# A change to a kernel

A Trainium2 kernel in Tile for eight cores. Each change is traced through the code before it is run; then its result is given, and at the end why.

## The inputs

From the reference program:

~~~python
D_MODEL = 1024
BATCH = 1
SEQ = 1024
DEPTH = 1
CONV_CH = D_MODEL
CONV_WIDTH = 31
RET_HEADS = 4
RET_QK_DIM = 256
RET_V_DIM = 512
RET_QK = RET_HEADS * RET_QK_DIM
RET_V = RET_HEADS * RET_V_DIM
RET_CHUNK = 128
ROPE_BASE = 10000.0
NORM_EPS = 1e-6
LN_EPS = 1e-5
SPLIT_SIZES = (
    CONV_CH,
    CONV_CH,
    CONV_CH,
    RET_QK,
    RET_QK,
    RET_V,
    RET_V,
    D_MODEL,
    D_MODEL,
)
IN_COLS = int(sum(SPLIT_SIZES))
SPLIT_POINTS = tuple(int(s) for s in np.cumsum(SPLIT_SIZES)[:-1])
kernel_name = "hybrid_conformer_conv_retention_gated_block"
_first_inputs = setup_float32
_narrow_inputs = setup_float32
~~~

The reference program's inputs, by name, type and shape, before any split over the cores:

~~~text
x: bfloat16 [1, 1024, 1024]
norm_gain: bfloat16 [1, 1024]
w_in: bfloat16 [1, 1024, 11264]
conv_dw_w: bfloat16 [1, 31, 1024]
conv_dw_b: bfloat16 [1, 1024]
conv_ln_g: bfloat16 [1, 1024]
conv_ln_b: bfloat16 [1, 1024]
w_conv_proj: bfloat16 [1, 1024, 1024]
ret_gn_g: bfloat16 [1, 2048]
w_ret_proj: bfloat16 [1, 2048, 1024]
w_out: bfloat16 [1, 1024, 1024]
final_gain: bfloat16 [1024]
~~~

## The kernel

This version passes the check below.

~~~python
import numpy as np
import ml_dtypes
from concourse import bass, mybir
from concourse.kernels.custom_comms.operand import get_peer_info
from concourse.libnrt import ArmIdentity
F32 = mybir.dt.float32
BF16 = mybir.dt.bfloat16
ACT = mybir.ActivationFunctionType
ALU = mybir.AluOpType
P = 128
N_ARMS = 128
WARM = 26
O_VAL, O_GLU, O_AG, O_Q, O_K, O_V, O_R, O_GA, O_GB = (
    0, 1024, 2048, 3072, 4096, 5120, 7168, 9216, 10240)
def input_shard_spec():
    return {}
def _rope_tables():
    inv = 10000.0 ** (-np.arange(0, 256, 2, dtype=np.float64) / 256)
    t = np.zeros((8, P, 4, 512), np.float64)
    for r in range(8):
        half, head = r // 4, r % 4
        pos = half * 512 + np.arange(512, dtype=np.float64)
        ang = inv[:, None] * pos[None, :]
        lg = np.log1p(-np.exp2(-5.0 - head))
        up, dn = np.exp(lg * pos), np.exp(-lg * pos) / 16.0
        t[r, :, 0] = np.cos(ang) * up
        t[r, :, 1] = np.sin(ang) * up
        t[r, :, 2] = np.cos(ang) * dn
        t[r, :, 3] = np.sin(ang) * dn
    return t.astype(ml_dtypes.bfloat16)
def _const_bf():
    c = np.zeros((P, 128 + 128 + 32 + 8), np.float32)
    c[:, 0:128] = np.eye(128)
    c[:, 128:256] = (np.arange(128)[None, :] >= np.arange(128)[:, None])
    c[:, 256:288] = (np.arange(128)[:, None] % 32 == np.arange(32)[None, :])
    for tau in range(31):
        c[tau, 288 + tau // 4] = 0.5
    return c.astype(ml_dtypes.bfloat16)
def _const_f():
    c = np.zeros((P, 128 + 4 + 8 + 256), np.float32)
    c[:, 0:128] = np.eye(128)
    for tau in range(31):
        c[tau, 128 + tau % 4] = 1.0
    for r in range(8):
        c[:, 132 + r] = r // 4
    c[:, 268:396] = np.arange(128)[:, None] % 32 == np.arange(128)[None, :] % 32
    c[:, 140:268] = np.arange(128)[:, None] % 64 == np.arange(128)[None, :] % 64
    return c
def kernel(tc, ins, outs):
    nc = tc.nc
    x, w_in = ins["x"], ins["w_in"]
    out = outs[0]
    rope_d = nc.inline_tensor(_rope_tables(), name="ropetab")
    cbf_d = nc.inline_tensor(_const_bf(), name="cbf")
    cf_d = nc.inline_tensor(_const_f(), name="cfp")
    u_d = [nc.dram_tensor(f"u_scratch{b}", [P, 544], BF16) for b in range(2)]
    with tc.sbuf_pool(name="sb", bufs=1) as sb, tc.sbuf_pool(name="tmp", bufs=2) as tmp, \
            tc.psum_pool(name="ps", bufs=8) as psp, tc.manual_schedule():
        def T2(name, shape, dt=BF16):
            return sb.tile(shape, dt, name=name, tag="t2", bufs=15)
        def T4(name, shape, dt=BF16):
            return sb.tile(shape, dt, name=name, tag="t4", bufs=7)
        def psum(name="pp", dt=F32, n=512):
            return psp.tile([P, n], dt, name=name, tag="pp")
        cbf = sb.tile([P, 296], BF16, name="cbf")
        cf = sb.tile([P, 396], F32, name="cf")
        ng = sb.tile([8, P], BF16, name="ng")
        vec = sb.tile([18, P], BF16, name="vec")
        nc.scalar.dma_start(cbf[:], cbf_d[:, :])
        nc.scalar.dma_start(cf[:], cf_d[:, :])
        nc.gpsimd.dma_start(ng[:], ins["norm_gain"].rearrange("o (a b) -> (o a) b", a=8))
        sp_pid = nc.sync.partition_id()
        pool_pid = nc.gpsimd.partition_id()
        sp_half, sp_q = sp_pid // 4, sp_pid % 4
        pl_q = pool_pid % 4
        xt = [T2(f"x{t}", [P, 1024]) for t in range(4)]
        wk = T4("wk", [P, 8, 256])
        def xload(t):
            nc.sync.dma_start(xt[t][:], x[0, bass.ds(sp_half * 512 + t * 128, 128), :])
        xload(0)
        xload(1)
        for k0 in (0, 4):
            nc.sync.dma_start(wk[:, k0:k0 + 4, :],
                              w_in[0].rearrange("(k p) c -> p k c", p=P)[:, k0:k0 + 4, bass.ds(sp_q * 256 + O_K, 256)])
        xload(2)
        xload(3)
        xh = sb.tile([32, 1024], BF16, name="xh")
        xo = sb.tile([P, 1024], BF16, name="xo")
        cw = sb.tile([31, 256], BF16, name="cw")
        nc.gpsimd.dma_start(cw[:], ins["conv_dw_w"][0, :, bass.ds(pl_q * 256, 256)])
        cw7 = sb.tile([7, 256], BF16, name="cw7")
        nc.gpsimd.dma_start(cw7[:], ins["conv_dw_w"][0, 24:31, bass.ds(pl_q * 256, 256)])
        nc.gpsimd.dma_start(vec[0:8, :], ins["conv_ln_g"].rearrange("o (a b) -> (o a) b", a=8))
        nc.gpsimd.dma_start(vec[8:16, :], ins["conv_ln_b"].rearrange("o (a b) -> (o a) b", a=8))
        nc.gpsimd.dma_start(vec[16:18, :], ins["conv_dw_b"].rearrange("o (a b) -> (o a) b", b=128)[bass.ds(pl_q * 2, 2), :])
        gnb = sb.tile([P, 512], BF16, name="gnb")
        fg2 = sb.tile([P, 512], BF16, name="fg2")
        fg4 = sb.tile([P, 256], BF16, name="fg4")
        sp_last = [None]
        def after(second, first):
            tc.add_manual_dep(second.ins, first.ins.name,
                              mybir.DependencyInfo(mybir.DependencyClass.Sync, mybir.DependencyReason.DATA),
                              reason="keeps the queue free for the exchange")
        def w8(name):
            return sb.tile([P, 8, 512], BF16, name=name, tag="w8", bufs=9)
        def wload(off, cols, name):
            t = T4(name, [P, 8, 256]) if cols == 256 else w8(name)
            src = w_in[0].rearrange("(k p) c -> p k c", p=P)
            nc.sync.dma_start(t[:], src[:, :, bass.ds(sp_q * cols + off, cols)])
            return t
        def wblock(nm, src, j, k0=0):
            t = w8(f"{nm}{j}{k0}")
            sp_last[0] = nc.sync.dma_start(t[:], src.rearrange("(k p) c -> p k c", p=P)[:, k0:k0 + 8, j * 512:(j + 1) * 512])
            return t
        rope = T4("rope", [P, 4, 512])
        wv = w8("wv")
        for k0 in (0, 4):
            nc.sync.dma_start(wv[:, k0:k0 + 4, :],
                              w_in[0].rearrange("(k p) c -> p k c", p=P)[:, k0:k0 + 4, bass.ds(sp_q * 512 + O_V, 512)])
        nc.sync.dma_start(xh[:], x[0, bass.ds(sp_half * 480, 32), :])
        nc.sync.dma_start(rope[:], rope_d[bass.ds(sp_pid, 1), :, :, :].rearrange("o p a b -> (o p) a b"))
        wglu = wload(O_GLU, 256, "wglu")
        wval = wload(O_VAL, 256, "wval")
        wq = wload(O_Q, 256, "wq")
        for h in range(2):
            nc.sync.dma_start(xo[h * 64:(h + 1) * 64, :], x[0, bass.ds(sp_pid * 64 + 512 * h, 64), :])
        nc.sync.dma_start(gnb[:], ins["ret_gn_g"][0:1, bass.ds(sp_q * 512, 512)].to_broadcast([P, 512]))
        wag = [[wblock("wag", w_in[0][:, O_AG:O_AG + 1024], j)] for j in range(2)]
        wr = wload(O_R, 512, "wr")
        wga = [[wblock("wga", w_in[0][:, O_GA:O_GA + 1024], 0)], [w8("wga10")]]
        ident = cbf[:, 0:128]
        cmask = cbf[:, 128:256]
        dmask = cbf[:, 256:288]
        bsel = cbf[0:31, 288:296]
        identf = cf[:, 0:128]
        ones1 = sb.tile([P, P], BF16, name="ones1")
        nc.vector.memset(ones1[:], 1.0)
        half_m = sb.tile([P, 8], F32, name="halfm")
        nc.vector.memset(half_m[:, 0:8], -0.5)
        ones_col = sb.tile([P, 1], BF16, name="ones_col")
        nc.vector.memset(ones_col[:], 1.0 / 1024)
        ones_bf = sb.tile([P, P], BF16, name="ones_bf")
        nc.vector.memset(ones_bf[:], 1.0 / 1024)
        ones_f = sb.tile([P, P], F32, name="ones_f")
        nc.vector.memset(ones_f[:], 1.0)
        eps_t = sb.tile([P, 1], F32, name="eps_t")
        nc.vector.memset(eps_t[:], 1e-6)
        ident2 = sb.tile([P, P], BF16, name="ident2")
        nc.vector.tensor_add(ident2[:], ident, ident)
        warm = sb.tile([P, 1], F32, name="warm")
        nc.scalar.activation(warm[:], half_m[:, 0:1], ACT.Silu)
        r_recv = sb.tile([P, 2, 512], BF16, name="r_recv")
        nc.vector.memset(r_recv[:], 0.0)
        u_recv = sb.tile([P, 8, 128], BF16, name="u_recv")
        o_recv = sb.tile([P, 8, 256], BF16, name="o_recv")
        f_recv = sb.tile([P, 8, 512], BF16, name="f_recv")
        f_rest = sb.tile([P, 4, 1024], BF16, name="f_rest")
        with tc.collective(replica_groups=[list(range(8))], sems=12,
                           shared_outs=[r_recv[:], u_recv[:], o_recv[:], f_recv[:], f_rest[:]]) as cc:
            s_r, s_u, s_o = cc.sems[0:3]
            s_f0, s_f, s_loc = (cc.sems[3], cc.sems[11]), cc.sems[4:8], cc.sems[8:11]
            def rsqrt(dst, src, eps):
                t = tmp.tile([P, 1], F32, name="rs_t")
                n = src.shape[0]
                nc.gpsimd.tensor_scalar(t[0:n], src, eps, None, op0=ALU.add)
                nc.gpsimd.tensor_tensor(dst, t[0:n], half_m[0:n, 0:1], op=ALU.pow)
            ngc = sb.tile([P, 8], F32, name="ngc")
            vps = psum("vps", BF16, 1024)
            pst = [[psum("tp") for _ in range(2)] for _ in range(2)]
            for _ in range(WARM):
                nc.tensor.matmul(pst[0][0][:, 0:128], ones1[:], ones1[:], start=True, stop=True)
            nc.tensor.transpose(vps[:, 0:8], ng[:], cbf[0:8, 0:8])
            nc.vector.tensor_copy(ngc[:], vps[:, 0:8])
            hT = sb.tile([P, 8, 544], BF16, name="hT")
            hTo = sb.tile([P, 8, 128], BF16, name="hTo")
            ss = sb.tile([P, 16], F32, name="ss")
            rst = sb.tile([P, 8], F32, name="rst")
            diags = []
            jA = T2("jA", [P, 1024])
            jD = T2("jD", [P, 1024])
            def stat_v(src, col, rows=P):
                nc.vector.scalar_tensor_tensor(jD[0:rows, 0:512], src[:, 512:1024], 1.0 / 1024, src[:, 512:1024],
                                               op0=ALU.mult, op1=ALU.mult, accum_out=ss[0:rows, 2 * col + 1:2 * col + 2])
            def stat_s(src, col, rows=P):
                nc.scalar.activation(jA[0:rows, 0:512], src[:, 0:512], ACT.Square, scale=1.0 / 32,
                                     accum_out=ss[0:rows, 2 * col:2 * col + 1])
                t = tmp.tile([P, 1], F32, name="rs_s")
                nc.gpsimd.tensor_scalar(t[0:rows], ss[0:rows, 2 * col:2 * col + 1], ss[0:rows, 2 * col + 1:2 * col + 2], 1e-6,
                                        op0=ALU.add, op1=ALU.add)
                nc.gpsimd.tensor_tensor(rst[0:rows, col:col + 1], t[0:rows], half_m[0:rows, 0:1], op=ALU.pow)
            def stat(src, col, rows=P):
                stat_v(src, col, rows)
                stat_s(src, col, rows)
            def diag(col, rows=P):
                d = sb.tile([P, P], BF16, name=f"diag{col}")
                nc.vector.tensor_scalar(d[0:rows, 0:rows], cbf[0:rows, 0:rows], rst[0:rows, col:col + 1], None, op0=ALU.mult)
                return d
            def x_T(t, tp):
                for hb in range(2):
                    for k4 in range(4):
                        nc.tensor.matmul(tp[hb][:, k4 * 128:(k4 + 1) * 128], xt[t][:, (hb * 4 + k4) * 128:(hb * 4 + k4 + 1) * 128],
                                         ident, start=True, stop=True)
                c = slice(32 + t * 128, 160 + t * 128)
                nc.vector.tensor_tensor(hT[:, 0:4, c], tp[0][:].rearrange("p (k s) -> p k s", k=4),
                                        ngc[:, 0:4].unsqueeze(2).to_broadcast([P, 4, 128]), op=ALU.mult)
                for kt in range(4, 8):
                    nc.scalar.activation(hT[:, kt, c], tp[1][:, (kt - 4) * 128:(kt - 3) * 128], ACT.Copy, scale=ngc[:, kt:kt + 1])
            def k_mm(t, kts):
                c0, n = t * 128, 128
                for kt in kts:
                    for b in range(2):
                        nc.tensor.matmul(kp[b][:, c0:c0 + n], wk[:, kt, b * 128:(b + 1) * 128],
                                         hT[:, kt, 32 + c0:32 + c0 + n], start=kt == 0 and t == 0, stop=kt == 7, skip_group_check=True)
            lo, hi = range(4), range(4, 8)
            x_T(0, pst[0])
            x_T(1, pst[1])
            kp = [psum("proj") for _ in range(2)]
            for kts in (lo, hi):
                for t in (0, 1):
                    k_mm(t, kts)
            stat(xt[0][:], 0)
            stat_v(xt[1][:], 1)
            x_T(2, [psum("tp") for _ in range(2)])
            x_T(3, [psum("tp") for _ in range(2)])
            for t in (2, 3):
                k_mm(t, range(8))
            stat_s(xt[1][:], 1)
            for t in (2, 3):
                stat(xt[t][:], t)
            kraw = T2("raw", [P, 2, 512])
            for b in range(2):
                nc.scalar.copy(kraw[:, b, :], kp[b][:])
            stat(xh[:], 4, 32)
            pidcol = sb.tile([32, 1], F32, name="pidcol")
            nc.gpsimd.tensor_copy(pidcol[:], cf[0:32, bass.ds(pool_pid + 132, 1)])
            nc.gpsimd.tensor_tensor(rst[0:32, 4:5], rst[0:32, 4:5], pidcol[:], op=ALU.mult)
            amat = sb.tile([31, 8, 4, 32], BF16, name="amat")
            for j in range(4):
                nc.gpsimd.tensor_scalar(amat[:, :, j, :], cw[:].rearrange("p (g c) -> p g c", g=8), cf[0:31, 128 + j:129 + j],
                                        None, op0=ALU.mult)
            def proj_T(w, dst):
                for b in range(2):
                    ps = psum("proj")
                    for kt in range(8):
                        nc.tensor.matmul(ps[:], w[:, kt, b * 128:(b + 1) * 128], hT[:, kt, 32:544],
                                         start=kt == 0, stop=kt == 7)
                    nc.scalar.copy(dst[:, b, :], ps[:])
            def rope_apply(raw, ci, dst):
                a = T2("rope_a", [P, 2, 512])
                b = T2("rope_b", [P, 2, 512])
                nc.vector.tensor_mul(a[:], raw[:], rope[:, ci:ci + 1, :].to_broadcast([P, 2, 512]))
                nc.vector.tensor_mul(b[:], raw[:], rope[:, ci + 1:ci + 2, :].to_broadcast([P, 2, 512]))
                nc.vector.tensor_sub(dst[:, 0, :], a[:, 0, :], b[:, 1, :])
                nc.vector.tensor_add(dst[:, 1, :], a[:, 1, :], b[:, 0, :])
            kT = T2("kT", [P, 2, 512])
            v = T4("v", [P, 4, 512], BF16)
            ks = sb.tile([P, 4, 256], BF16, name="ks")
            snap = [T2(f"snap{t}", [P, 2, 512]) for t in range(4)]
            def v_mm(t, ps, kts):
                for kt in kts:
                    nc.tensor.matmul(ps[:], hT[:, kt, 32 + t * 128:32 + (t + 1) * 128], wv[:, kt, :],
                                     start=kt == 0, stop=kt == 7)
            def vproj(t, ps=None):
                if ps is None:
                    ps = psum("vps")
                    v_mm(t, ps, range(8))
                else:
                    v_mm(t, ps, range(4, 8))
                nc.scalar.activation(v[:, t, :], ps[:], ACT.Copy, scale=rst[:, t:t + 1])
            def by_half(widths):
                for arm in tc.SwitchCoreId([mybir.EngineType.PE], n=N_ARMS):
                    yield widths[arm.logical % 8 // 4]
            def state(t):
                def mm(w):
                    for b in range(2):
                        nc.tensor.matmul(ups[b][:, 0:w], ks[:, t, b * 128:(b + 1) * 128], v[:, t, 0:w], start=t == 0, stop=True,
                                         skip_group_check=True)
                if t == 3:
                    for w in by_half((512, 1)):
                        mm(w)
                else:
                    mm(512)
                for b in range(2):
                    if b == 0:
                        nc.scalar.copy(snap[t][:, b, :], ups[b][:])
                    else:
                        nc.vector.tensor_copy(snap[t][:, b, :], ups[b][:])
            vp = [psum("vps") for _ in range(2)]
            for t in range(2):
                v_mm(t, vp[t], range(4))
            vproj(0, vp[0])
            rps = psum("rowf")
            for t in range(4):
                d = diag(t)
                nc.tensor.matmul(rps[:, t * 128:(t + 1) * 128], ones1[:], d[:], start=True, stop=True)
            rbc = sb.tile([P, 544], BF16, name="rbc")
            nc.vector.tensor_copy(rbc[:, 32:544], rps[:])
            nc.vector.tensor_tensor(rope[:, 2:4, :], rope[:, 2:4, :], rbc[:, 32:544].unsqueeze(1).to_broadcast([P, 2, 512]), op=ALU.mult)
            vps = psum("vps", BF16, 1024)
            nc.tensor.transpose(vps[:, 0:18], vec[:], cbf[0:18, 0:18])
            vcol = sb.tile([P, 18], F32, name="vcol")
            for b in range(2):
                nc.tensor.transpose(vps[:, 32 + 8 * b:39 + 8 * b], cw7[:, b * 128:(b + 1) * 128], cbf[0:7, 0:7])
            nc.vector.tensor_copy(vcol[:], vps[:, 0:18])
            wt7 = sb.tile([P, 16], F32, name="wt7")
            nc.vector.tensor_scalar(wt7[:], vps[:, 32:48], 0.5, None, op0=ALU.mult)
            vproj(1, vp[1])
            rope_apply(kraw, 2, kT)
            dh = diag(4, 32)
            hps = psum("hps")
            for kt in range(8):
                nc.tensor.matmul(hps[:, kt * 32:(kt + 1) * 32], xh[:, kt * 128:(kt + 1) * 128], ident[0:32, 0:32],
                                 start=True, stop=True)
            vproj(2)
            stat(xo[:], 5)
            do = diag(5)
            kps = psum("kps", BF16, 1024)
            for t in range(4):
                for b in range(2):
                    nc.tensor.transpose(kps[:, t * 256 + b * 128:t * 256 + (b + 1) * 128], kT[:, b, t * 128:(t + 1) * 128], ident)
            nc.vector.tensor_copy(ks[:].rearrange("p t d -> p (t d)"), kps[:])
            wps = psum("wps")
            for g in range(8):
                nc.tensor.matmul(wps[:, g * 8:(g + 1) * 8], amat[:, g, :, :].rearrange("p j c -> p (j c)"), bsel, start=True, stop=True)
            wcol = sb.tile([P, 64], BF16, name="wcol")
            nc.vector.tensor_copy(wcol[:], wps[:, 0:64])
            nc.tensor.matmul(hps[:, 256:288], ones1[0:32, :], dh[0:32, 0:32], start=True, stop=True)
            nc.vector.tensor_copy(rbc[:, 0:32], hps[:, 256:288])
            nc.vector.tensor_tensor(hT[:, :, 0:32], hps[:, 0:256].rearrange("p (k s) -> p k s", k=8),
                                    ngc[:, 0:8].unsqueeze(2).to_broadcast([P, 8, 32]), op=ALU.mult)
            w4 = T4("w4", [P, 8, 6, 32], BF16)
            for g in range(8):
                nc.gpsimd.tensor_tensor(w4[:, g], wcol[:, g * 8:g * 8 + 6].unsqueeze(2).to_broadcast([P, 6, 32]),
                                        dmask.unsqueeze(1).to_broadcast([P, 6, 32]), op=ALU.mult)
            G = T4("G", [P, 4, 512], BF16)
            acc = T4("acc", [P, 2, 512], F32)
            ups = [psp.tile([P, 512], F32, name=f"ups{i}", tag="pp") for i in range(2)]
            vproj(3)
            u4 = [sb.tile([P, 4, 540], BF16, name=f"u4{b}") for b in range(2)]
            for b in range(2):
                nc.vector.memset(u4[b][96:128, :, 539:540], 0.0)
            wgb0 = w8("wgb0")
            us = []
            for b in range(2):
                u = tmp.tile([P, 544], BF16, name="u")
                us.append(u)
                pg = [psum("pg") for _ in range(2)]
                pv = [psum("pv") for _ in range(2)]
                for w, pp in ((wglu, pg), (wval, pv)):
                    for i in (1, 0):
                        for kt in range(8):
                            nc.tensor.matmul(pp[i][:, 0:272], w[:, kt, b * 128:(b + 1) * 128], hT[:, kt, i * 272:(i + 1) * 272],
                                             start=kt == 0, stop=kt == 7)
                        if b == 0 and w is wglu and i == 1:
                            state(0)
                    if (b, w) != (1, wval):
                        state(1 if b == 0 and w is wglu else 2 if b == 0 else 3)
                rows = [rbc[:, i * 272:(i + 1) * 272] for i in range(2)]
                gs, th = [], []
                for i in range(2):
                    gs.append(tmp.tile([P, 272], F32, name="gs"))
                    nc.vector.tensor_mul(gs[i][:], pg[i][:, 0:272], rows[i])
                    th.append(tmp.tile([P, 272], BF16, name="th"))
                    nc.scalar.activation(th[i][:], gs[i][:], ACT.Tanh, scale=0.5)
                for i in range(2):
                    nc.vector.scalar_tensor_tensor(gs[i][:], th[i][:], 1.0, pv[i][:, 0:272], op0=ALU.add, op1=ALU.mult)
                    nc.vector.tensor_mul(u[:, i * 272:(i + 1) * 272], gs[i][:], rows[i])
                nc.sync.dma_start(u_d[b][:, :], u[:])
                nc.sync.dma_start(wgb0[:, 4 * b:4 * b + 4, :],
                                  w_in[0].rearrange("(k p) c -> p k c", p=P)[:, 4 * b:4 * b + 4, O_GB:O_GB + 512])
                for j in range(4):
                    n = 540 if j < 3 else 539
                    nc.sync.dma_start(u4[b][32 * j:32 * j + 32, :, 0:n],
                                      u_d[b][:, :].rearrange("(g c) s -> c g s", c=32)[:, :, j + 2:j + 2 + n])
            def tap(b, j):
                if j == 0:
                    nc.scalar.activation(acc[:, b], us[b][:, 26:538], ACT.Identity, scale=wt7[:, 8 * b:8 * b + 1], bias=vcol[:, 16 + b:17 + b])
                else:
                    nc.vector.scalar_tensor_tensor(acc[:, b], us[b][:, 26 + j:538 + j], wt7[:, 8 * b + j:8 * b + j + 1], acc[:, b],
                                                   op0=ALU.mult, op1=ALU.add)
            tap(0, 0)
            nc.sync.dma_start(wga[1][0][:], w_in[0].rearrange("(k p) c -> p k c", p=P)[:, :, O_GA + 512:O_GA + 1024])
            wgb = [[wgb0], [wblock("wgb", w_in[0][:, O_GB:O_GB + 1024], 1)]]
            wcp = [[w8("wcp0")]]
            for hb in range(2):
                ops_ = psum("ops")
                for k4 in range(4):
                    kt = hb * 4 + k4
                    nc.tensor.matmul(ops_[:, k4 * 128:(k4 + 1) * 128], xo[:, kt * 128:(kt + 1) * 128], do[:], start=True, stop=True)
                nc.vector.tensor_tensor(hTo[:, hb * 4:hb * 4 + 4, :], ops_[:].rearrange("p (k s) -> p k s", k=4),
                                        ngc[:, hb * 4:hb * 4 + 4].unsqueeze(2).to_broadcast([P, 4, 128]), op=ALU.mult)
            qraw = T2("raw", [P, 2, 512])
            proj_T(wq, qraw)
            qT = T2("qT", [P, 2, 512])
            nc.vector.tensor_tensor(rope[:, 0:2, :], rope[:, 0:2, :], rbc[:, 32:544].unsqueeze(1).to_broadcast([P, 2, 512]), op=ALU.mult)
            tap(0, 1)
            tap(0, 2)
            rope_apply(qraw, 0, qT)
            tap(1, 0)
            for j in range(1, 5):
                tap(1, j)
                tap(0, j + 2)
            for j in (5, 6):
                tap(1, j)
            def proj_own(ws, rhs, kts, mid=None):
                for hb in range(2):
                    ps = psum("own")
                    for b4 in range(4):
                        if mid and (hb, b4) == (0, 2):
                            mid()
                        for kt in range(kts):
                            nc.tensor.matmul(ps[:, b4 * 128:(b4 + 1) * 128], ws[hb][kt // 8][:, kt % 8, b4 * 128:(b4 + 1) * 128], rhs(kt),
                                             start=kt == 0, stop=kt == kts - 1)
                    yield ps
            def gate(ws, func, scale, g, mid=None):
                for hb, ps in enumerate(proj_own(ws, lambda kt: hTo[:, kt, :], 8, mid)):
                    nc.scalar.activation(g[:, hb * 4:hb * 4 + 4, :], ps[:].rearrange("p (k s) -> p k s", k=4), func, scale=scale)
                    yield
            u_send = T2("u_send", [P, 8, 128])
            sag = T2("sag", [P, 8, 128])
            for _ in gate(wag, ACT.Silu, 1.0, sag):
                pass
            for arm in tc.SwitchCoreId([mybir.EngineType.Pool], n=N_ARMS):
                r = arm.logical % 8
                base = arm.logical - r
                if r < 4:
                    dst = ArmIdentity_of(base + r + 4)
                    peer = get_peer_info(arm.pa, dst)
                    cc.remote_dma(r_recv[:], snap[3][:], remote_sem=s_r, pid=peer.peer_pid,
                                  routing_id=peer.peer_routing_id, dma_engine_mask=peer.peer_dma_mask)
                else:
                    src = ArmIdentity_of(base + r - 4)
                    peer = get_peer_info(src, arm.pa)
                    cc.wait_inc(s_r, bin(peer.peer_dma_mask).count("1"), acquire=[r_recv[:]])
            for b in range(2):
                ps = psum("cps")
                for t4 in range(6):
                    for gg in range(4):
                        g = 4 * b + gg
                        nc.tensor.matmul(ps[32 * gg:32 * gg + 32, :], w4[:, g, t4, :], u4[b][:, gg, 4 * t4:4 * t4 + 512],
                                         start=t4 == 0, stop=t4 == 5, tile_position=(0, 32 * gg), skip_group_check=True)
                u_evac = nc.vector.tensor_tensor(u_send[:].rearrange("p r (b s) -> p r b s", b=2)[:, :, b, :],
                                                 ps[:].rearrange("p (r s) -> p r s", r=8),
                                                 acc[:, b].rearrange("p (r s) -> p r s", r=8), op=ALU.add)
            inc_u = cc.remote_dma_broadcast_einops(u_recv[:], u_send[:], remote_sem=s_u, rearrange="R P S F -> S P R F")
            for k0 in (0, 4):
                sp_last[0] = nc.sync.dma_start(wcp[0][0][:, k0:k0 + 4, :], ins["w_conv_proj"][0].rearrange("(k p) c -> p k c", p=P)[:, k0:k0 + 4, 0:512])
            for t in range(3):
                nc.vector.tensor_add(snap[t][:], snap[t][:], r_recv[:])
            after(sp_last[0], u_evac)
            wcp.append([wblock("wcp", ins["w_conv_proj"][0], 1)])
            wrp = [[wblock("wrp", ins["w_ret_proj"][0], j, k0) for k0 in (0, 8)] for j in range(2)]
            wou = [[w8("wou0")]]
            def wou_half(j, k0):
                sp_last[0] = nc.sync.dma_start(wou[j][0][:, k0:k0 + 4, :], ins["w_out"][0].rearrange("(k p) c -> p k c", p=P)
                                               [:, k0:k0 + 4, j * 512:(j + 1) * 512])
            wou_half(0, 0)
            cc.wait_inc(s_u, inc_u, acquire=[u_recv[:]])
            scm = sb.tile([P, 4, P], BF16, name="scm")
            for t in range(4):
                ps = psum("rps")
                for kt in range(8):
                    nc.tensor.matmul(ps[:], hT[:, kt, 32 + t * 128:32 + (t + 1) * 128], wr[:, kt, :],
                                     start=kt == 0, stop=kt == 7)
                    if t == 2 and kt == 1:
                        uv = u_recv[:].rearrange("p (h q) (b s) -> p (q b) h s", h=2, b=2)
                        mps = psum("mps")
                        for cb in range(8):
                            nc.tensor.matmul(mps[:, 0:128].rearrange("p (h s) -> p h s", h=2), ones_bf[:], uv[:, cb], start=cb == 0, stop=cb == 7)
                        mean = sb.tile([P, 128], F32, name="mean")
                        nc.scalar.copy(mean[:], mps[:, 0:128])
                        dT = T2("dT", [P, 8, 128])
                        nc.vector.tensor_tensor(dT[:].rearrange("p k (h s) -> p k h s", h=2), uv,
                                                mean[:].rearrange("p (h s) -> p h s", h=2).unsqueeze(1).to_broadcast([P, 8, 2, 64]), op=ALU.subtract)
                        sq = T2("sq", [P, 8, 128])
                        nc.vector.tensor_mul(sq[:], dT[:], dT[:])
                    if t == 3 and kt == 2:
                        vps2 = psum("vps2")
                        for cb in range(8):
                            nc.tensor.matmul(vps2[:, 0:1], sq[:, cb, :], ones_col[:], start=cb == 0, stop=cb == 7)
                        vsb = sb.tile([P, 1], F32, name="vsb")
                        nc.vector.tensor_copy(vsb[:], vps2[:, 0:1])
                        lr = sb.tile([P, 1], F32, name="lr")
                        rsqrt(lr[:], vsb[:], 1e-5)
                        ldiag = sb.tile([P, P], F32, name="ldiag")
                        nc.vector.tensor_scalar(ldiag[:], identf, lr[:], None, op0=ALU.mult)
                sg = tmp.tile([P, 512], BF16, name="sg")
                nc.scalar.activation(sg[:], ps[:], ACT.Silu, scale=rst[:, t:t + 1])
                nc.vector.tensor_mul(G[:, t, :], sg[:], gnb[:])
                if t == 0:
                    sc = psum("sc")
                    for c in range(4):
                        for b in range(2):
                            nc.tensor.matmul(sc[:, c * 128:(c + 1) * 128], kT[:, b, c * 128:(c + 1) * 128],
                                             qT[:, b, c * 128:(c + 1) * 128], start=b == 0, stop=b == 1)
                    nc.vector.tensor_tensor(scm[:], sc[:].rearrange("p (c s) -> p c s", c=4),
                                            cmask.unsqueeze(1).to_broadcast([P, 4, P]), op=ALU.mult)
            ga = T2("ga", [P, 8, 128])
            uf = T2("uf", [P, 8, 128])
            def ln_end():
                rps2 = psum("rps2")
                nc.tensor.matmul(rps2[:, 0:128], ones_f[:], ldiag[:], start=True, stop=True)
                lrb = sb.tile([P, 128], BF16, name="lrb")
                nc.scalar.copy(lrb[:], rps2[:, 0:128])
                z = T2("z", [P, 8, 128])
                nc.vector.tensor_tensor(z[:], dT[:], lrb[:].unsqueeze(1).to_broadcast([P, 8, 128]), op=ALU.mult)
                for cb in range(8):
                    (nc.vector if cb < 5 else nc.gpsimd).tensor_scalar(z[:, cb, :], z[:, cb, :], vcol[:, cb:1 + cb], vcol[:, 8 + cb:9 + cb],
                                            op0=ALU.mult, op1=ALU.add)
                nc.scalar.activation(uf[:], z[:], ACT.Silu)
            ga_it = gate(wga, ACT.Tanh, 0.5, ga, ln_end)
            next(ga_it)
            next(ga_it)
            o_send = T4("o_send", [P, 8, 256], BF16)
            st8 = sb.tile([P, 4, 2], F32, name="st8")
            rr = sb.tile([P, 4], F32, name="rr")
            rdiag = sb.tile([P, 4, P], BF16, name="rdiag")
            ogs = []
            pos = []
            for c in range(4):
                po = psum("po")
                S = r_recv if c == 0 else snap[c - 1]
                def cross(w):
                    for b in range(2):
                        nc.tensor.matmul(po[:, 0:w], qT[:, b, c * 128:(c + 1) * 128], S[:, b, 0:w], start=b == 0, stop=False,
                                         skip_group_check=True)
                if c == 0:
                    for w in by_half((1, 512)):
                        cross(w)
                else:
                    cross(512)
                nc.tensor.matmul(po[:], scm[:, c, :], v[:, c, :], start=False, stop=True, skip_group_check=True)
                pos.append(po)
            def ret_stat(c):
                bst = tmp.tile([P, 6], F32, name="bst")
                nc.vector.bn_stats(bst[:], pos[c][:])
                nc.vector.bn_aggr(st8[:, c, :], bst[:])
                rsqrt(rr[:, c:c + 1], st8[:, c, 1:2], 1e-5)
            def ret_norm(c):
                og = tmp.tile([P, 512], BF16, name=f"og{c}", bufs=1)
                nc.vector.scalar_tensor_tensor(og[:], pos[c][:], st8[:, c, 0:1], G[:, c, :], op0=ALU.subtract, op1=ALU.mult)
                nc.vector.tensor_scalar(rdiag[:, c, :], ident, rr[:, c:c + 1], None, op0=ALU.mult)
                ogs.append(og)
            for c in (0, 1):
                ret_stat(c)
            for c in range(4):
                ret_norm(c)
                if c < 2:
                    ret_stat(c + 2)
            nc.vector.tensor_mul(uf[:], uf[:], sag[:])
            def ret_out(c):
                pt = psum("pt")
                for e in range(4):
                    nc.tensor.matmul(pt[:, e * 128:(e + 1) * 128], ogs[c][:, e * 128:(e + 1) * 128], rdiag[:, c, :], start=True, stop=True)
                return (nc.scalar.copy if c < 3 else nc.vector.tensor_copy)(
                    o_send[:].rearrange("p r (e s) -> p r e s", e=4)[:, 2 * c:2 * c + 2, :, :],
                    pt[:].rearrange("p (e r s) -> p r e s", e=4, r=2))
            gb = T2("gb", [P, 8, 128])
            gb_it = gate(wgb, ACT.Tanh, 0.5, gb)
            next(gb_it)
            ret_out(0)
            ret_out(1)
            next(gb_it)
            ret_out(2)
            o_evac = ret_out(3)
            inc_o = cc.remote_dma_broadcast_einops(o_recv[:], o_send[:], remote_sem=s_o, rearrange="R P S F -> S P R F")
            wou.append([w8("wou1")])
            wou_half(1, 0)
            after(sp_last[0], o_evac)
            wou_half(0, 4)
            wou_half(1, 4)
            for j in range(4):
                nc.sync.dma_start(fg4[32 * j:32 * j + 32, :],
                                  ins["final_gain"].rearrange("(o d) -> o d", o=1)[:, j * 256:(j + 1) * 256].to_broadcast([32, 256]))
            for j in range(2):
                nc.sync.dma_start(fg2[64 * j:64 * j + 64, :],
                                  ins["final_gain"].rearrange("(o d) -> o d", o=1)[:, j * 512:(j + 1) * 512].to_broadcast([64, 512]))
            cc.wait_inc(s_o, inc_o, acquire=[o_recv[:]])
            ov = o_recv[:].rearrange("p (h q) (e s) -> p (q e) h s", h=2, e=4)
            m = T2("m", [P, 8, 128])
            t1 = T2("t1", [P, 8, 128])
            for hb, ps in enumerate(proj_own(wcp, lambda kt: uf[:, kt, :], 8)):
                nc.vector.scalar_tensor_tensor(t1[:, hb * 4:hb * 4 + 4, :], ga[:, hb * 4:hb * 4 + 4, :], 1.0,
                                               ps[:].rearrange("p (k s) -> p k s", k=4), op0=ALU.add, op1=ALU.mult)
            jk = T2("jk", [P, 1024])
            def yb_mm(ps, h, hb, blocks):
                for b4 in blocks:
                    for kt in range(16):
                        nc.tensor.matmul(ps[:, b4 * 64:(b4 + 1) * 64], wrp[hb][kt // 8][:, kt % 8, b4 * 128:(b4 + 1) * 128],
                                         ov[:, kt, h, :], start=kt == 0, stop=kt == 15)
            def yb_gate(ps, h, hb, lo=0, hi=4):
                rows = (slice(None), slice(hb * 4 + lo, hb * 4 + hi), slice(h * 64, (h + 1) * 64))
                t2 = tmp.tile([P, 4, 64], BF16, name="t2")
                nc.vector.scalar_tensor_tensor(t2[:, lo:hi], gb[rows], 1.0,
                                               ps[:, lo * 64:hi * 64].rearrange("p (k s) -> p k s", k=hi - lo),
                                               op0=ALU.add, op1=ALU.mult)
                nc.vector.tensor_add(m[rows], t1[rows], t2[:, lo:hi])
            def yb(h, hb):
                ps = psum("yb")
                yb_mm(ps, h, hb, range(4))
                yb_gate(ps, h, hb)
            pieces = ((0, 64, 2), (64, 32, 4), (96, 32, 4))
            def out_mm(i, ps, cbs):
                r0, n, nj = pieces[i]
                w = 1024 // nj
                for cb in cbs:
                    for j in range(nj):
                        if cb < 0:
                            lhsT, rhs = ident2[:, r0:r0 + n], xo[:, j * w:(j + 1) * w]
                        else:
                            c0 = j * w
                            lhsT, rhs = m[:, cb, r0:r0 + n], wou[c0 // 512][0][:, cb, c0 % 512:c0 % 512 + w]
                        nc.tensor.matmul(ps[n * j:n * j + n, 0:w], lhsT, rhs, start=cb < 0, stop=cb == 7,
                                         tile_position=(0, n * j), skip_group_check=True)
            rgs, frs = {}, {}
            def sumsq(i, ps, mid=None):
                w = 1024 // pieces[i][2]
                sq1 = sb.tile([P, 1], F32, name=f"sq1{i}")
                rg = rgs[i] = T2(f"rg{i}", [P, 512], BF16 if i else F32)
                nc.scalar.activation(jk[:, 0:w], ps[:, 0:w], ACT.Square, scale=0.5 / 32, accum_out=sq1[:])
                pp = psum("pair")
                nc.tensor.matmul(pp[:, 0:1], cf[:, 140:268] if i == 0 else cf[:, 268:396], sq1[:], start=True, stop=True)
                nc.vector.scalar_tensor_tensor(rg[:, 0:w], ps[:, 0:w], 0.5, (fg2 if i == 0 else fg4)[:], op0=ALU.mult, op1=ALU.mult)
                if mid:
                    mid()
                fr = frs[i] = sb.tile([P, 1], F32, name=f"fr{i}")
                nc.scalar.activation(fr[:], pp[:, 0:1], ACT.Abs_reciprocal_sqrt, bias=eps_t[:])
            fs = {}
            def finish(i):
                if i == 0:
                    mine = f_recv[:, 0, :]
                    nc.scalar.activation(mine, rgs[i][:, 0:512], ACT.Copy, scale=frs[i][:])
                else:
                    fs[i] = T2(f"fs{i}", [P, 256])
                    mine = fs[i][:]
                    nc.vector.tensor_scalar(mine, rgs[i][:, 0:256], frs[i][:], None, op0=ALU.mult)
                for arm in tc.SwitchCoreId([mybir.EngineType.Pool], n=N_ARMS):
                    r = arm.logical % 8
                    if r:
                        peer = get_peer_info(arm.pa, ArmIdentity_of(arm.logical - r))
                        if i == 0:
                            parts, sem = [(f_recv[:, r, :], mine)], s_f0[r // 4]
                        else:
                            p0 = 64 * (i - 1) + 32 * (r // 4)
                            parts = [(f_rest[p0:p0 + 32, r % 4, j * 256:(j + 1) * 256], fs[i][32 * j:32 * j + 32, :]) for j in range(4)]
                            sem = s_f[2 * (i - 1) + r // 4]
                        for dst, src in parts:
                            cc.remote_dma(dst, src, remote_sem=sem, pid=peer.peer_pid, routing_id=peer.peer_routing_id,
                                          dma_engine_mask=peer.peer_dma_mask, local_sem=s_loc[i])
                        if i == 2:
                            n = bin(peer.peer_dma_mask).count("1")
                            for k, src in enumerate((f_recv[:, 0, :], fs[1][:], fs[2][:])):
                                cc.wait_inc(s_loc[k], 4 * n if k else n, acquire_for_writing=[src])
            def own_slot(i, engs):
                for j, eng in enumerate(engs):
                    o = f_rest[64 * (i - 1):64 * (i - 1) + 32, 0, j * 256:(j + 1) * 256]
                    (eng.copy if eng is nc.scalar else eng.tensor_copy)(o, fs[i][32 * j:32 * j + 32, :])
            nc.scalar.activation(warm[:], eps_t[:], ACT.Abs_reciprocal_sqrt)
            yb(0, 0)
            yb(0, 1)
            fps = [psum("fps")]
            out_mm(0, fps[0], range(-1, 8))
            ps = psum("yb")
            yb_mm(ps, 1, 0, (0, 1))
            sumsq(0, fps[0])
            yb_mm(ps, 1, 0, (2, 3))
            yb_gate(ps, 1, 0)
            finish(0)
            for lo in (0, 2):
                ps = psum("yb")
                yb_mm(ps, 1, 1, (lo, lo + 1))
                yb_gate(ps, 1, 1, lo, lo + 2)
            fps += [psum("fps") for _ in range(2)]
            out_mm(1, fps[1], range(-1, 8))
            out_mm(2, fps[2], range(-1, 4))
            sumsq(1, fps[1])
            out_mm(2, fps[2], range(4, 8))
            finish(1)
            sumsq(2, fps[2], lambda: own_slot(1, (nc.vector, nc.vector, nc.gpsimd, nc.scalar)))
            finish(2)
            own_slot(2, (nc.vector, nc.vector, nc.scalar, nc.scalar))
            for arm in tc.SwitchCoreId([mybir.EngineType.Pool, mybir.EngineType.SP, mybir.EngineType.Activation], n=N_ARMS):
                if arm.logical % 8 == 0:
                    def arrivals(ranks, each):
                        return each * sum(bin(get_peer_info(ArmIdentity_of(arm.logical + q), arm.pa).peer_dma_mask).count("1") for q in ranks)
                    cc.wait_inc(s_f0[0], arrivals(range(1, 4), 1), acquire=[f_recv[:, 1:4, :]])
                    cc.wait_inc(s_f0[1], arrivals(range(4, 8), 1), acquire=[f_recv[:, 4:8, :]])
                    for b in range(4):
                        near = b % 2 == 0
                        cc.wait_inc(s_f[b], arrivals(range(1, 4) if near else range(4, 8), 4),
                                    acquire=[f_rest[32 * b:32 * b + 32, 1 if near else 0:4, :]])
                    for g in range(2):
                        for j in range(2):
                            rows = out[0].rearrange("(h g r s) (j d) -> h g j s r d", h=2, g=2, r=4, j=2)[0, g, j]
                            nc.sync.dma_start(rows, f_recv[64 * j:64 * j + 64, 4 * g:4 * g + 4, :])
                    for b in range(4):
                        rows = out[0].rearrange("(h g r i s) d -> h g i s r d", h=2, g=2, r=4, i=2)[1, b % 2, b // 2]
                        (nc.scalar if b % 2 else nc.sync).dma_start(rows, f_rest[32 * b:32 * b + 32, :, :])
def ArmIdentity_of(logical):
    for k in range(N_ARMS):
        a = _ARMS[k]
        if a.logical == logical:
            return a.pa
    raise AssertionError(logical)
_ARMS = [ArmIdentity(k, n=N_ARMS) for k in range(N_ARMS)]
~~~

## The check

Each version is built for the chip and then run in the instruction-level simulator with its race detector on. The run must end, and the outputs must be finite and agree with the reference within bounds. A version can fail by a data race, a semaphore race, a deadlock, NaN or inf, wrong values, a read of memory that it has not written, or a refusal by the build. The simulator fills memory that was never written with NaN and refuses most reads of bytes that still belong to an earlier tile. Tile gives a tile its slot at its first write; tiles of one tag take their slots in the order in which the code first writes them, while other ready work may be reordered; a deadlock over slots is found when the kernel is built.

## Change 1, to the kernel above

~~~diff
--- before.py
+++ after.py
@@ -88,8 +88,8 @@
         xo = sb.tile([P, 1024], BF16, name="xo")
         cw = sb.tile([31, 256], BF16, name="cw")
         nc.gpsimd.dma_start(cw[:], ins["conv_dw_w"][0, :, bass.ds(pl_q * 256, 256)])
-        cw7 = sb.tile([7, 256], BF16, name="cw7")
-        nc.gpsimd.dma_start(cw7[:], ins["conv_dw_w"][0, 24:31, bass.ds(pl_q * 256, 256)])
+        cw11 = sb.tile([11, 256], BF16, name="cw11")
+        nc.gpsimd.dma_start(cw11[:], ins["conv_dw_w"][0, 20:31, bass.ds(pl_q * 256, 256)])
         nc.gpsimd.dma_start(vec[0:8, :], ins["conv_ln_g"].rearrange("o (a b) -> (o a) b", a=8))
         nc.gpsimd.dma_start(vec[8:16, :], ins["conv_ln_b"].rearrange("o (a b) -> (o a) b", a=8))
         nc.gpsimd.dma_start(vec[16:18, :], ins["conv_dw_b"].rearrange("o (a b) -> (o a) b", b=128)[bass.ds(pl_q * 2, 2), :])
@@ -300,10 +300,10 @@
             nc.tensor.transpose(vps[:, 0:18], vec[:], cbf[0:18, 0:18])
             vcol = sb.tile([P, 18], F32, name="vcol")
             for b in range(2):
-                nc.tensor.transpose(vps[:, 32 + 8 * b:39 + 8 * b], cw7[:, b * 128:(b + 1) * 128], cbf[0:7, 0:7])
+                nc.tensor.transpose(vps[:, 32 + 16 * b:43 + 16 * b], cw11[:, b * 128:(b + 1) * 128], cbf[0:11, 0:11])
             nc.vector.tensor_copy(vcol[:], vps[:, 0:18])
-            wt7 = sb.tile([P, 16], F32, name="wt7")
-            nc.vector.tensor_scalar(wt7[:], vps[:, 32:48], 0.5, None, op0=ALU.mult)
+            wt11 = sb.tile([P, 32], F32, name="wt11")
+            nc.vector.tensor_scalar(wt11[:], vps[:, 32:64], 0.5, None, op0=ALU.mult)
             vproj(1, vp[1])
             rope_apply(kraw, 2, kT)
             dh = diag(4, 32)
@@ -372,13 +372,21 @@
                     n = 540 if j < 3 else 539
                     nc.sync.dma_start(u4[b][32 * j:32 * j + 32, :, 0:n],
                                       u_d[b][:, :].rearrange("(g c) s -> c g s", c=32)[:, :, j + 2:j + 2 + n])
-            def tap(b, j):
-                if j == 0:
-                    nc.scalar.activation(acc[:, b], us[b][:, 26:538], ACT.Identity, scale=wt7[:, 8 * b:8 * b + 1], bias=vcol[:, 16 + b:17 + b])
+            def tap(b, j, e=nc.vector):
+                w = wt11[:, 16 * b + j:16 * b + j + 1]
+                x = us[b][:, 22 + j:534 + j]
+                if e is nc.scalar:
+                    nc.scalar.activation(acc[:, b], x, ACT.Identity, scale=w, bias=vcol[:, 16 + b:17 + b])
+                elif e is nc.gpsimd:
+                    pr = G[:, 2 * (j % 2):2 * (j % 2) + 2, :].rearrange("p t d -> p (t d)").bitcast(F32)
+                    nc.scalar.activation(pr, x, ACT.Copy, scale=w)
+                    nc.gpsimd.tensor_add(acc[:, b], acc[:, b], pr)
                 else:
-                    nc.vector.scalar_tensor_tensor(acc[:, b], us[b][:, 26 + j:538 + j], wt7[:, 8 * b + j:8 * b + j + 1], acc[:, b],
-                                                   op0=ALU.mult, op1=ALU.add)
-            tap(0, 0)
+                    e.scalar_tensor_tensor(acc[:, b], x, w, acc[:, b], op0=ALU.mult, op1=ALU.add)
+            tap(0, 0, nc.scalar)
+            for j in range(1, 5):
+                tap(0, j, nc.gpsimd)
+            tap(1, 4, nc.scalar)
             nc.sync.dma_start(wga[1][0][:], w_in[0].rearrange("(k p) c -> p k c", p=P)[:, :, O_GA + 512:O_GA + 1024])
             wgb = [[wgb0], [wblock("wgb", w_in[0][:, O_GB:O_GB + 1024], 1)]]
             wcp = [[w8("wcp0")]]
@@ -393,15 +401,14 @@
             proj_T(wq, qraw)
             qT = T2("qT", [P, 2, 512])
             nc.vector.tensor_tensor(rope[:, 0:2, :], rope[:, 0:2, :], rbc[:, 32:544].unsqueeze(1).to_broadcast([P, 2, 512]), op=ALU.mult)
-            tap(0, 1)
-            tap(0, 2)
+            tap(1, 5)
+            tap(1, 6)
             rope_apply(qraw, 0, qT)
-            tap(1, 0)
-            for j in range(1, 5):
+            tap(0, 5)
+            for j in range(7, 11):
                 tap(1, j)
-                tap(0, j + 2)
-            for j in (5, 6):
-                tap(1, j)
+                tap(0, j - 1)
+            tap(0, 10)
             def proj_own(ws, rhs, kts, mid=None):
                 for hb in range(2):
                     ps = psum("own")
@@ -434,11 +441,11 @@
                     cc.wait_inc(s_r, bin(peer.peer_dma_mask).count("1"), acquire=[r_recv[:]])
             for b in range(2):
                 ps = psum("cps")
-                for t4 in range(6):
+                for t4 in range(5 + b):
                     for gg in range(4):
                         g = 4 * b + gg
                         nc.tensor.matmul(ps[32 * gg:32 * gg + 32, :], w4[:, g, t4, :], u4[b][:, gg, 4 * t4:4 * t4 + 512],
-                                         start=t4 == 0, stop=t4 == 5, tile_position=(0, 32 * gg), skip_group_check=True)
+                                         start=t4 == 0, stop=t4 == 4 + b, tile_position=(0, 32 * gg), skip_group_check=True)
                 u_evac = nc.vector.tensor_tensor(u_send[:].rearrange("p r (b s) -> p r b s", b=2)[:, :, b, :],
                                                  ps[:].rearrange("p (r s) -> p r s", r=8),
                                                  acc[:, b].rearrange("p (r s) -> p r s", r=8), op=ALU.add)
@@ -474,7 +481,7 @@
                                                 mean[:].rearrange("p (h s) -> p h s", h=2).unsqueeze(1).to_broadcast([P, 8, 2, 64]), op=ALU.subtract)
                         sq = T2("sq", [P, 8, 128])
                         nc.vector.tensor_mul(sq[:], dT[:], dT[:])
-                    if t == 3 and kt == 2:
+                    if t == 3 and kt == 4:
                         vps2 = psum("vps2")
                         for cb in range(8):
                             nc.tensor.matmul(vps2[:, 0:1], sq[:, cb, :], ones_col[:], start=cb == 0, stop=cb == 7)
~~~

### Trace

1. Hunks in order.
   - `cw7` [7,256] becomes `cw11` [11,256], filled from conv rows 20:31.
   - The transposes into `vps` go from `32 + 8*b : 39 + 8*b` to `32 + 16*b : 43 + 16*b`. `wt7` [P,16] becomes `wt11` [P,32], read from `vps[:, 32:64]`.
   - `tap` gains an engine argument. Its GpSimd form uses `G` (tag t4) as fp32 scratch. Several calls move earlier.
   - The later tap calls are renumbered.
   - The conv matmul loop runs `5 + b` groups instead of 6, with stop at `4 + b`.
   - The variance block moves from kt 2 to kt 4 at t = 3.

2. `cw11`: the rows `20:31` number 11, matching 11 partitions, and the DMA writes all 256 columns. The transpose takes `cw11[:, b*128:(b+1)*128]` ([11,128]) with `cbf[0:11, 0:11]` and gives [128,11]. For b = 0 the target is columns 32..42, for b = 1 columns 48..58. In bf16 these start at bytes 64 and 96, both word aligned. The old name `cw7` has no reader left.

3. Does every column read into `wt11` have a writer? The readers of this `vps` are `vps[:, 0:18]` and `vps[:, 32:64]`. Its writers are the `vec` transpose (columns 0..17) and the two `cw11` transposes (32..42 and 48..58). By name, 43..47 and 59..63 have no writer.

4. That is refined by the odd count. The Trainium skill's page on PSUM states that a transpose of 2-byte elements writes two slots as one 4-byte word and pairs a last lone slot with zero. Eleven elements therefore write twelve: 32..43 and 48..59. What stays unwritten is 44..47 (bytes 88..95) and 60..63 (bytes 120..127), two whole words in each gap.

5. The same count for the passing code: 7 elements at 32 write 32..39, and 7 at 40 write 40..47. The read `vps[:, 32:48]` was therefore covered entirely, thanks to the padded slot. The stride of 16 against 11 columns breaks this coverage. The passing read gives no evidence that a gap is allowed.

6. What do those gap bytes hold? All PSUM tiles share `tag="pp"` with `bufs=8`. First writes in order:
   - the first `vps` makes 1, `pst` brings 5, `kp` 7;
   - the `tp` pairs for x_T(2) and x_T(3) bring 9 and 11;
   - the `vp` pair brings 13, `rps` 14, and this second `vps` is the 15th.
   
   With eight slots, its bank was held by an earlier tile. The earlier holders that can have been released include `tp` and `kp` tiles written across all 512 fp32 columns, and the first `vps`. Bytes 88..95 and 120..127 are thus left from an earlier tile, or were never written if that first `vps` held the bank.

7. Is the read of the gap harmless because the values are unused? `wt11` columns 12..15 and 28..31 receive them. `tap` uses `16*b + j` with j from 0 to 10 for b = 0 and from 4 to 10 for b = 1, so 0..10 and 20..26. No output depends on the gaps. Yet the instruction `tensor_scalar(wt11[:], vps[:, 32:64], ...)` itself reads them, and the check refuses most reads of bytes that still belong to an earlier tile. It sits on the straight line of the code, so every core and every schedule executes it. This is the finding.

8. Tap arithmetic. Previously j = 0 stood for row 24 at offset 26; now j = 0 stands for row 20 at offset 22, the same difference of 2. The last slice, j = 10, is `us[b][:, 32:544]`, within 544 columns.
   - b = 0: matmul groups 0..4 cover rows 0..19. Taps are 0 (ScalarE), 1..4 (GpSimd), 5, then 6..9 by `tap(0, j - 1)`, then 10. All of rows 20..30 appear once.
   - b = 1: groups 0..5 cover rows 0..23. Taps are 4 (ScalarE), 5, 6, then 7..10, so rows 24..30 once each.
   - Each accumulator starts with an ACTIVATE that overwrites `acc[:, b]` and adds the bias once.

9. `G` as scratch. `G[:, 0:2, :]` is 1024 contiguous bf16 elements, 2048 bytes, viewed as 512 fp32; j odd takes the upper half, 2:4. The product is written by ScalarE and read by GpSimd, all in SBUF, with fp32 operands of equal shape [P,512]. Reuse at j = 3 of the half used at j = 1 is a write after read on the same tile, which Tile orders. The later `nc.vector.tensor_mul(G[:, t, :], sg[:], gnb[:])` likewise follows the last GpSimd add that read the same bytes.

10. Could moving `G`'s first write earlier stall the slots of t4? There are seven: `wk`, `rope`, `wglu`, `wval`, `wq`, `v`, `w4`. Then `acc` is first written at `tap(0, 0, nc.scalar)` and `G` at `tap(0, 1, nc.gpsimd)`, still `acc` before `G`. `wk` ended at `k_mm`, and `wglu` and `wval` end with the second trip of the u loop, ahead of both. Slots are therefore available without waiting on anything later.

11. Conv matmuls: for b = 0, t4 runs 0..4 and stop falls on 4; for b = 1, 0..5 with stop on 5. The `w4` and `u4` slices are unchanged for those trips. The start flag still opens each group in its own column tile.

12. Variance block at kt = 4: `sq` is written at t = 2, and `ldiag` is still produced before `ln_end` reads it. The `vps2` tile is allocated between matmuls of the open `ps` group in another bank. Nothing is lost by two extra trips.

13. Weighing: one fault, the read of the unwritten words in `vps[:, 32:64]`, certain on any schedule and met early, well before the taps. Wrong values do not follow, since those columns of `wt11` are unused. The remaining doubt is whether the refusal applies at the granularity of words within the tile. The forecast is a refused read of bytes that hold another tile's data.

Verdict before the run: it reads memory that it has not written, or goes out of bounds (chance of passing: 20 in 100).

### Result

The version read memory that it had not written, or went out of bounds.

~~~text
concourse.bass_interp.WorkerFailure: Worker process crashed during simulation: 1 (exit code 1), 2 (exit code 1), 3 (exit code 1), 4 (exit code 1), 5 (exit code 1), 6 (exit code 1), 7 (exit code 1), 8 (exit code 1)
Worker 1 raised RuntimeError: Attempt to read data for psum tensor vps_424 (id: 15) accessed memory that's potentially conflicting with
- tp_295 (line 64, id: 9)
(The other workers' errors are in this exception's `raised`, and on stderr.)
~~~

## Trying a fix

Steps 4 to 7 found it. `vps_424`, id 15, is step 6's fifteenth tile; `tp_295`, id 9, is the ninth, a `tp` of `x_T(2)`. Its bytes remain in columns 44..47 and 60..63. The read of `vps[:, 32:64]` must leave out both gaps.

~~~diff
--- before.py
+++ after.py
@@ -304,5 +304,6 @@
             nc.vector.tensor_copy(vcol[:], vps[:, 0:18])
             wt11 = sb.tile([P, 32], F32, name="wt11")
-            nc.vector.tensor_scalar(wt11[:], vps[:, 32:64], 0.5, None, op0=ALU.mult)
+            for b in range(2):
+                nc.vector.tensor_scalar(wt11[:, 16 * b:16 * b + 11], vps[:, 32 + 16 * b:43 + 16 * b], 0.5, None, op0=ALU.mult)
             vproj(1, vp[1])
             rope_apply(kraw, 2, kT)
~~~

Each read now takes exactly the eleven columns that its transpose wrote, 32..42 and 48..58. The columns of `wt11` left unwritten, 11..15 and 27..31, have no reader, since `tap` uses 0..10 and 20..26. No tile or slot is added, only one Vector instruction. The remaining risk is a fault further on, such as the scratch in `G` or the moved taps, but the row count and the tile order there hold on recount. Chance of passing: 88 in 100.

The patched version passed the check.

The run confirms that reads of columns 32..42 and 48..58 alone pass, and no second fault showed; the patched version was not run on a chip. The patch cures the fault: the stale words are no longer read, and all eleven taps stay. Its price is one more Vector instruction. The code shows another way, not run: a stride of 12 in the transposes, in `wt11`, in the read and in the index of `tap` would close the gaps through the padded slots.

## Why change 1 failed

The deciding rule comes from the stated check, and the message bears it out: the simulator refuses most reads of bytes that still belong to an earlier tile, this `tensor_scalar`'s among them, whether or not the result is used. Before the change, two 7-column transposes at stride 8, each padded by one slot, covered all of 32..47.

On a chip the stale words would land only in `wt11` columns 12..15 and 28..31, which `16 * b + j` with j up to 10 never reads, so only the checker objects (not run).

The trace in hindsight. Steps 3 to 5 and 7 decided it and hold: written columns against the read `vps[:, 32:64]`, and the refusal.

One detail in step 6 is false: "First writes in order: the first `vps` makes 1". The warm matmuls write `pst[0][0]` before the transpose into that `vps`, so `vps` is the second first write. The total of fifteen stands.

Step 6 left open what held the bank, an earlier tile or the first `vps`; the message answers with a `tp` tile. The doubt in step 13 about refusal inside a tile is settled: the simulator refused a read with gaps of two words. The patched version passed with the taps, the scratch in `G` and the later variance block in place, so no second fault was hidden behind the first.

To carry over. When a change alters the width or stride of PE transposes packed into a reused PSUM bank, list the columns they write, with the word padding for 2-byte elements, and compare them with every column the evacuating instruction reads, unused ones included.
